# A change to a kernel

A Trainium2 kernel in Tile for eight cores. Each change is traced through the code before it is run; then its result is given, and at the end why.

## The inputs

From the reference program:

~~~python
D_MODEL = 1024
BATCH = 1
SEQ = 256
DEPTH = 2
N_A_LAYERS = (DEPTH + 1) // 2
N_C_LAYERS = DEPTH // 2
D_FF = 4 * D_MODEL
EPS = 1e-6
NEG = -1e30
CONV_WIDTH = D_MODEL // 2
CONV_GROUPS = 8
CONV_K = 3
MLA_HEADS = 8
MLA_NOPE = 64
MLA_ROPE = 32
MLA_V = 64
MLA_KV_RANK = 256
MLA_Q_RANK = 3 * MLA_KV_RANK
ROPE_THETA = 10000.0
MLA_Q_BLOCK = 128
A_IN = 3 * CONV_WIDTH + MLA_Q_RANK + MLA_KV_RANK + MLA_ROPE
A_MIX = CONV_WIDTH + MLA_HEADS * MLA_V
NSA_HEADS = 16
NSA_GROUPS = 4
NSA_REP = NSA_HEADS // NSA_GROUPS
NSA_DH = 64
CMP_LEN = 32
CMP_STRIDE = 16
SLC_LEN = 64
N_SEL = 16
WINDOW = 512
NSA_Q_BLOCK = 32
FORCE_BONUS = 1e4
KV_W = NSA_GROUPS * NSA_DH
C_MIX = NSA_HEADS * NSA_DH
C_IN = C_MIX + 6 * KV_W + 3 * NSA_HEADS
kernel_name = "hybrid_shortconv_mla_nsa_trunk"
_drawn_inputs = setup_float32
def setup_float32(seed: int = 0) -> dict:
    key = jax.random.key(0)
    ks = jax.random.split(key, 24)
    nA, nC, D = N_A_LAYERS, N_C_LAYERS, D_MODEL
    gain = lambda k, shape: 1.0 + _normal(k, shape, 0.05)
    return {
        "x": _normal(ks[0], (BATCH, SEQ, D), 1.0),
        "norm_mix_pre": gain(ks[1], (DEPTH, D)),
        "norm_mix_post": gain(ks[2], (DEPTH, D)),
        "norm_mlp_pre": gain(ks[3], (DEPTH, D)),
        "norm_mlp_post": gain(ks[4], (DEPTH, D)),
        "mlp_w1": _normal(ks[5], (DEPTH, D, D_FF), D ** -0.5),
        "mlp_w2": _normal(ks[6], (DEPTH, D_FF, D), D_FF ** -0.5),
        "a_w_in": _normal(ks[7], (nA, D, A_IN), D ** -0.5),
        "a_conv_w": _normal(ks[8], (nA, CONV_K, CONV_WIDTH), CONV_K ** -0.5),
        "a_q_norm": gain(ks[9], (nA, MLA_Q_RANK)),
        "a_w_q_up": _normal(ks[10], (nA, MLA_Q_RANK, MLA_HEADS * (MLA_NOPE + MLA_ROPE)), MLA_Q_RANK ** -0.5),
        "a_kv_norm": gain(ks[11], (nA, MLA_KV_RANK)),
        "a_w_kv_up": _normal(ks[12], (nA, MLA_KV_RANK, MLA_HEADS * (MLA_NOPE + MLA_V)), MLA_KV_RANK ** -0.5),
        "a_w_out": _normal(ks[13], (nA, A_MIX, D), A_MIX ** -0.5),
        "c_w_in": _normal(ks[14], (nC, D, C_IN), D ** -0.5),
        "c_cmp_pe_k": _normal(ks[15], (nC, CMP_LEN, NSA_DH), 0.1),
        "c_cmp_w1_k": _normal(ks[16], (nC, CMP_LEN, NSA_DH, NSA_DH), (CMP_LEN * NSA_DH) ** -0.5),
        "c_cmp_w2_k": _normal(ks[17], (nC, NSA_DH, NSA_DH), NSA_DH ** -0.5),
        "c_cmp_pe_v": _normal(ks[18], (nC, CMP_LEN, NSA_DH), 0.1),
        "c_cmp_w1_v": _normal(ks[19], (nC, CMP_LEN, NSA_DH, NSA_DH), (CMP_LEN * NSA_DH) ** -0.5),
        "c_cmp_w2_v": _normal(ks[20], (nC, NSA_DH, NSA_DH), NSA_DH ** -0.5),
        "c_w_out": _normal(ks[21], (nC, C_MIX, D), C_MIX ** -0.5),
    }
def setup_float32(seed=0):
    import zlib
    import numpy as np
    out = dict(_drawn_inputs(seed))
    spreads = {}
    factors = {'a_q_norm': 7.798, 'a_kv_norm': 4.996, 'c_cmp_pe_k': 8.0}
    for name, (base, spread) in spreads.items():
        noise = np.random.default_rng([zlib.crc32(name.encode()), seed]).standard_normal(out[name].shape)
        drawn = base * np.exp(spread * noise) if base else spread * noise
        out[name] = __import__('jax').numpy.asarray(drawn.astype(out[name].dtype))
    for name, factor in factors.items():
        out[name] = (out[name] * factor).astype(out[name].dtype)
    return out
def setup_inputs():
    return {k: jnp.asarray(v).astype(jnp.bfloat16) for k, v in setup_float32(0).items()}
~~~

## The kernel

This version passes the check below. Parts that the changes do not touch are left out, as marked.

~~~python
import math
import numpy as np
import ml_dtypes
import concourse.bass as bass
from concourse import mybir
A8 = ("core_a", "core_b", "hbm")
BF = mybir.dt.bfloat16
F32 = mybir.dt.float32
ACT = mybir.ActivationFunctionType
ALU = mybir.AluOpType
AX = mybir.AxisListType
GROUPS = [list(range(8))]
EPS = 1e-6
STAGE = 4
def input_shard_spec():
    return {
        "mlp_w1": (None, None, A8),
        "mlp_w2": (None, A8, None),
        "a_conv_w": (None, None, A8),
        "a_w_q_up": (None, None, A8),
        "a_w_kv_up": (None, None, A8),
        "c_w_out": (None, A8, None),
    }
def consts():
    bf = ml_dtypes.bfloat16
    f = np.float32
    P = np.arange(128)[:, None]
# ... lines 28 to 61 left out
    has = np.stack([(np.arange(128) >= 31), np.ones(128)], 1).astype(f)
    blkj = (P // 32 == np.arange(4)[None, :]).astype(f)
# ... lines 64 to 74 left out
    def __init__(self, tile):
        self.t, self.o = tile, 0
    def take(self, n):
        self.o += n
        return self.t[:, self.o - n:self.o]
def kernel(tc, ins, outs):
# ... lines 81 to 89 left out
    ENG = mybir.EngineType
    ENG = mybir.EngineType
    with tc.sbuf_pool(name="w", bufs=1) as wp, tc.sbuf_pool(name="act", bufs=2) as sp, \
            tc.psum_pool(name="ps", bufs=1) as pp, \
            tc.manual_schedule(engines={ENG.PE, ENG.Activation, ENG.DVE, ENG.SP, ENG.Pool}):
        NB = {"ps": 3, "s": 4, "w": 1}
        def ps(dt=F32, tag="ps"):
            return pp.tile([128, 512 if dt == F32 else 1024], dt, name=tag, tag=tag, bufs=NB[tag])
        def wt(shape, dt, name):
            return wp.tile(shape, dt, name=name)
        mm = nc.tensor.matmul
        act = nc.scalar.activation
        V = nc.vector
        P = nc.gpsimd
        SP = nc.sync
# ... lines 105 to 114 left out
        P.affine_select(out=idt[:], in_=idt[:], compare_op=ALU.not_equal, fill=1.0, base=0, pattern=[[-1, 128]],
                        channel_multiplier=1)
        ident = idt[:]
        GL = wt([8, 128], BF, "GL")
        P.dma_start(out=GL[0:6], in_=ins["a_q_norm"][0].rearrange("(k p) -> k p", p=128))
        P.dma_start(out=GL[6:8], in_=ins["a_kv_norm"][0].rearrange("(k p) -> k p", p=128))
        convw = wt([3, 64], BF, "convw")
        P.dma_start(out=convw[:], in_=ins["a_conv_w"][0])
# ... lines 123 to 168 left out
        eps, eps8 = kc_[:, 0:1], kc_[:, 1:2]
        ones = wt([128, 128], F32, "ones")
# ... lines 171 to 182 left out
        pc = wt([128, 4, 32], BF, "pc")
        V.memset(pc[:], 0.0)
        w1bd = wt([128, 32, 128], BF, "w1bd")
        wbank = ps(tag="w")
        def warm(n):
            for _ in range(n):
                mm(wbank[:], lhsT=zer[:, 0:128], rhs=zer[:], start=True, stop=True)
        def after(dma, trigger):
            tc.add_manual_dep(dma.ins, trigger.ins.name,
                              mybir.DependencyInfo(mybir.DependencyClass.Sync, mybir.DependencyReason.DATA),
                              reason="a prefetch behind an exchange")
        class Exchange:
            def __init__(self, dsts):
                self.dsts = dsts
                self.cm = tc.collective(replica_groups=GROUPS, shared_outs=dsts, sems=len(dsts))
                self.cc = self.cm.__enter__()
            def send(self, srcs, pat):
                cc, trig, incs = self.cc, [], []
                pats = pat if isinstance(pat, list) else [pat] * len(srcs)
                for j, src in enumerate(srcs):
                    incs.append(cc.remote_dma_broadcast_einops(self.dsts[j], src, remote_sem=cc.sems[j], **pats[j]))
                    trig.append(cc.last_trigger)
                for j, dst in enumerate(self.dsts):
                    cc.wait_inc(cc.sems[j], incs[j], acquire=[dst])
                self.cm.__exit__(None, None, None)
                return trig
        def open_a2a(pieces):
            rvs = [sp.tile([128, 2, wd], BF, name="rv%d_%d" % (n, wd), bufs=1) for n, wd in enumerate(pieces)]
            return pieces, rvs, Exchange([r[:] for r in rvs])
        def open_gather(more=()):
            hg = [sp.tile([128, 8, 4, 32], BF, name="hg%d" % c) for c in range(2)]
            return hg, Exchange([h.rearrange("p r q t -> p r (q t)") for h in hg] + list(more))
        QUARTERS, THIRDS = (256, 256, 256, 256), (512, 384, 128)
        GATHER = {"repeat": "R p f -> S p R f"}
        A2A = {"rearrange": "R (S t) a f -> S (R t) a f"}
        def rpow(src_ap, shape, scale, bias, power, name):
            l_ = sp.tile(list(shape), F32, name=name + "_ln", bufs=1 if shape[1] > 4 else 2)
            act(l_[:], src_ap, ACT.Ln, scale=scale, bias=bias)
            r_ = sp.tile(list(shape), F32, name=name, bufs=1 if shape[1] > 4 else 2)
            act(r_[:], l_[:], ACT.Exp, scale=power)
            return r_, l_
        def out_proj(yT, w, fill, opened, then, gaps=()):
# ... lines 225 to 227 left out
            K = len(ks[0])
            o = 0
            where = []
            for n, wd in enumerate(pieces):
                pm = sp.tile([128, 2, wd], BF, name="pm%d_%d" % (n, wd), bufs=1)
# ... lines 233 to 265 left out
        def ssq(src, dt=F32):
            junk = sp.tile([128, 256], BF, name="junk")
            s = sp.tile([128, 1], dt, name="ss" + str(dt)[-4:])
            with nc.allow_low_precision(reason="four quarter sums, added up in float32 by the PE"):
                act(junk[:], src, ACT.Square, accum_out=s[:])
            return s
        def ssq_blk(src, bank=None):
            s = ssq(src, BF)
            t = (ps() if bank is None else bank)[:, 320:321]
            mm(t, lhsT=blk, rhs=s[:], start=True, stop=True, skip_group_check=True)
            return t
        def post_norm(m, x, gpost, bias, ggp=None, xgp=None, dt=F32):
# ... lines 278 to 280 left out
            if ggp is not None:
                mg = sp.tile([128, 256], BF, name="mg")
# ... lines 283 to 286 left out
            else:
                mgp = sp.tile([128, 256], F32, name="mgp")
# ... lines 289 to 294 left out
            if ggp is not None:
                dg = sp.tile([128, 128], BF, name="dgn")
# ... lines 297 to 300 left out
                hs = [sp.tile([128, 4, 32], BF, name="hs%d" % c) for c in range(2)]
                mgp = sp.tile([128, 256], F32, name="mgp")
# ... lines 303 to 309 left out
            xo = sp.tile([128, 256], dt, name="xres" + str(dt)[-4:], bufs=4)
            V.scalar_tensor_tensor(xo[:], mgp[:], rs[:], x[:], ALU.mult, ALU.add)
            return xo, hs
        def hperm(hg, k):
            return hg[k % 2][:, :, k // 2, :].rearrange("p r (a t) -> p a r t", a=2)
        def hnat(hg, k):
            return hg[k % 2][:, :, k // 2, :]
        KORD = [0, 2, 4, 6, 1, 3, 5, 7]
        def mlp_bias(x):
            t = ssq_blk(x[:])
            um = sp.tile([128, 1], F32, name="u_m")
            V.tensor_scalar(um[:], t, 1 / 1024.0, EPS, ALU.mult, ALU.add)
            b = sp.tile([128, 1], F32, name="b_m")
            V.scalar_tensor_tensor(b[:], um[:], EPS, um[:], ALU.mult, ALU.mult)
            return b
        def mlp(l, hg, side, fill, opened, then, gaps=()):
            aT = sp.tile([128, 4, 256], BF, name="aT")
            for m0 in (0, 2):
# ... lines 328 to 334 left out
                for j in range(2):
                    m = m0 + j
                    r = sp.tile([128, 256], BF, name="relu")
# ... lines 338 to 344 left out
        exL = Exchange([latg[:], ssg.rearrange("p j f -> p (j f)")])
        warm(6)
        xh = wt([128, 8, 256], BF, "xh")
        pts = [ps(BF, tag="s") for _ in range(4)]
        def transpose_x(i):
            for k in range(8):
                o = (k % 2) * 256 + i * 128
                nc.tensor.transpose(pts[k // 2][:, o:o + 128], xn[:, i, k * 128:(k + 1) * 128], ident)
        transpose_x(0)
        transpose_x(1)
# ... lines 355 to 358 left out
        gm1 = wt([128, 8], F32, "gm1")
        V.tensor_scalar(gm1[:], pg[:, 0:8], -1.0, None, ALU.add)
        wide = lambda g, a, b: g[:, a:b].unsqueeze(2).broadcast_to([128, b - a, 128])
        wd = wt([128, 8, 128], BF, "wd")
        P.tensor_mul(wd[:, 4:8], w1t[:, 4:8], wide(gm1, 4, 8))
        ssx = wt([128, 2], F32, "ssx")
        junkx = wt([128, 1024], BF, "junkx")
        for i in range(2):
            act(junkx[:], xn[:, i], ACT.Square, accum_out=ssx[:, i:i + 1])
        for kk, cp in enumerate((V.tensor_copy, nc.scalar.copy, V.tensor_copy, nc.scalar.copy)):
            cp(xh[:, 2 * kk:2 * kk + 2].rearrange("p k f -> p (k f)"), pts[kk][:, 0:512])
        V.tensor_mul(wd[:, 0:4], w1t[:, 0:4], wide(gm1, 0, 4))
        V.tensor_copy(w3t[:, :, 96:112], w3t[:, :, 80:96])
        V.tensor_copy(w3t[:, :, 112:128], w3t[:, :, 64:80])
        act(w3t[:, 7], w3t[:, 7], ACT.Copy, scale=g8[:, 7:8])
        pgl, T1 = ps(), ps()
        for j in range(16):
# ... lines 376 to 387 left out
        for j, sx_ in enumerate((sxf, sxl)):
            for i in range(2):
                V.tensor_scalar(dgx[:, j, i, i * 128:(i + 1) * 128], ident, sx_[:, i:i + 1], None, ALU.mult)
        lat = wt([128, 256], BF, "lat")
        act(lat[:], T1[:, 0:256], ACT.Copy, scale=gainf[:])
        sq1 = wt([128, 256], BF, "sq1")
        act(sq1[:], T1[:, 0:256], ACT.Square)
        V.tensor_mul(w3t[:, 0:7], w3t[:, 0:7], wide(g8, 0, 7))
        prb, T3 = ps(), ps()
        for j in range(4):
            mm(prb[:, 0:256], lhsT=onesb[:], rhs=dgx[:, j // 2, j % 2], start=j == 0, stop=j == 3)
        prk = ps(tag="s")
        prow2 = prk[0:2, 256:384]
# ... lines 401 to 408 left out
        after(SP.dma_start(out=w2t[:, :, 64:128], in_=wa[:, :, bass.ds(pid_s * 64, 64)]), tl[1])
# ... lines 410 to 416 left out
        def load_m1(l):
            s = ins["mlp_w1"][l].rearrange("(k p) c -> p k c", p=128)
            return [SP.dma_start(out=m1[l][:, j * 4:j * 4 + 4], in_=s[:, j * 4:j * 4 + 4]) for j in range(2)]
        def load_m2(l, j):
            s = ins["mlp_w2"][l].rearrange("(k p) c -> p k c", p=128)
            return SP.dma_start(out=m2[l][:, j * 2:j * 2 + 2], in_=s[:, j * 2:j * 2 + 2])
# ... lines 423 to 428 left out
        for i in range(2):
            mm(prk[0:64, i * 128:(i + 1) * 128], lhsT=epo[:], rhs=dgx[:, 0, i, i * 128:(i + 1) * 128], start=i == 0,
               stop=False, skip_group_check=True)
        rbc, lbc = rpow(prb[:, 0:256], [128, 256], 1 / 1024.0, eps, -0.5, "rbc")
        rc = wt([128, 256], F32, "rc")
        V.tensor_mul(rc[64:128], rbc[64:128], cs[64:128])
        V.tensor_copy(wq[:, :, 96:112], wq[:, :, 80:96])
        V.tensor_copy(wq[:, :, 112:128], wq[:, :, 64:80])
        kp = wt([128, 256], F32, "kp")
        V.scalar_tensor_tensor(kp[64:128], T3[64:128, 0:256], 8.0 ** 0.5, rc[64:128], ALU.mult, ALU.mult)
        rbc2 = wt([64, 256], F32, "rbc2")
        act(rbc2[:], lbc[0:64], ACT.Exp, scale=-1.0)
        hv = wt([64, 256], F32, "hv")
        nc.scalar.copy(hv[:], T3[0:64, 0:256])
        convf = wt([64, 3], F32, "convf")
        V.tensor_copy(convf[:], pgl[0:64, 1:4])
        epsu = wt([128, 2, 2], F32, "epsu")
        V.tensor_scalar(epsu[:, :, 0], ssx[:], 768 * EPS / 1024.0, 768 * EPS * EPS, ALU.mult, ALU.add)
        V.tensor_scalar(epsu[:, :, 1], ssx[:], EPS / 1024.0, EPS * EPS, ALU.mult, ALU.add)
        kT = wt([128, 256], F32, "kT")
        V.tensor_add(kT[64:96], kp[64:96], kp[96:128])
        V.tensor_add(kT[96:128], kp[64:96], kp[96:128])
        s = ps(tag="s")
        mm(s[:, 0:384], lhsT=ident, rhs=tri2[:], start=True, stop=False, skip_group_check=True)
        warm(2)
        pq, pkk = ps(), ps()
        for i in range(2):
            for j in range(2):
                mm(prk[0:64, i * 128:(i + 1) * 128], lhsT=selkv[:, i * 64:(i + 1) * 64], rhs=ssg[:, j], start=False,
                   stop=j == 1, skip_group_check=True)
        for r in range(6):
            mm(pq[:, 0:256], lhsT=wq[:, r], rhs=latg[:, r], start=r == 0, stop=r == 5)
        for r in range(2):
            mm(pkk[0:64, 0:256], lhsT=wkv[:, r, 0:64], rhs=latg[:, 6 + r], start=r == 0, stop=r == 1)
# ... lines 463 to 466 left out
        qT = wt([128, 256], F32, "qT")
        rkb, _ = rpow(prk[0:64, 0:256], [64, 256], 0.125, eps8[0:64], -0.5, "rkb")
        V.tensor_mul(qT[64:128], pq[64:128, 0:256], cs[64:128])
        nc.scalar.copy(qT[0:64], pq[0:64, 0:256])
        V.tensor_mul(kT[0:64], pkk[0:64, 0:256], rkb[:])
        rt4 = wt([128, 2, 2], F32, "rt4")
        V.tensor_add(rt4[:], prt[:, 0:4].rearrange("p (i j) -> p i j", j=2), epsu[:])
        rtl = wt([128, 2, 2], F32, "rtl")
        act(rtl[:], rt4[:], ACT.Ln)
        rtok = wt([128, 2, 2], F32, "rtok")
        act(rtok[:], rtl[:], ACT.Exp, scale=-0.5)
        pv = ps()
        for i in range(2):
            for r in range(2):
                mm(pv[:, i * 64:(i + 1) * 64], lhsT=latg[:, 6 + r, i * 128:(i + 1) * 128], rhs=wkv[:, r, 64:128],
                   start=r == 0, stop=r == 1)
        mm(s[:, 0:256], lhsT=qT[:, 128:256], rhs=kT[:, 0:256], start=False, stop=True, skip_group_check=True)
        mm(s[:, 256:384], lhsT=qT[:, 0:128], rhs=kT[:, 0:128], start=False, stop=True, skip_group_check=True)
        T2 = [ps(tag="s"), ps()]
        for o in (0, 1):
            for k in range(8):
                mm(T2[o][64 * o:64 * o + 64, 0:256], lhsT=w2t[:, k, 64 * o:64 * o + 64], rhs=xh[:, k], start=k == 0, stop=k == 7)
        nm = wt([128, 2], F32, "nmA")
        V.reduce_max(nm[:, 1:2], s[:, 0:256], AX.X, negate=True)
        V.reduce_max(nm[:, 0:1], s[:, 256:384], AX.X, negate=True)
        nb = wt([128, 2], F32, "nbA")
        V.tensor_mul(nb[:], nm[:], rtok[:, :, 0])
        prA = wt([128, 384], BF, "prA")
        smA = wt([128, 2], F32, "smA")
        for i, sl_ in ((1, slice(0, 256)), (0, slice(256, 384))):
            act(prA[:, sl_], s[:, sl_], ACT.Exp, bias=nb[:, i:i + 1], scale=rtok[:, i, 0:1], accum_out=smA[:, i:i + 1])
        gbc = wt([128, 256], F32, "gbc")
        nc.scalar.copy(gbc[64:128], T2[1][64:128, 0:256])
# ... lines 500 to 502 left out
        for i in range(2):
            V.tensor_scalar(vA[:, i], pv[:, i * 64:(i + 1) * 64], rtok[:, i, 1:2], None, ALU.mult)
        ca = wt([64, 256], F32, "ca")
        V.tensor_mul(ca[:], T2[0][0:64, 0:256], rbc2[:])
        f = wt([128, 2], F32, "fA")
        def prob_scale(i, sl_):
            V.tensor_scalar(prA[:, sl_], prA[:, sl_], f[:, i:i + 1], None, ALU.mult)
        V.reciprocal(f[:, 1:2], smA[:, 1:2])
        V.tensor_mul(u[:, 2:258], hv[:], ca[:])
        prob_scale(1, slice(0, 256))
        V.reciprocal(f[:, 0:1], smA[:, 0:1])
        cv = wt([128, 256], F32, "cv")
        V.tensor_scalar(cv[0:64], u[:, 2:258], convf[:, 2:3], None, ALU.mult)
        prob_scale(0, slice(256, 384))
        V.scalar_tensor_tensor(cv[0:64], u[:, 1:257], convf[:, 1:2], cv[0:64], ALU.mult, ALU.add)
        def transpose_p(pr1, pr0, pt):
            nc.tensor.transpose(pt[:, 128:256], pr1[:, 0:128], ident)
            nc.tensor.transpose(pt[:, 256:384], pr1[:, 128:256], ident)
            nc.tensor.transpose(pt[:, 0:128], pr0, ident)
        warm(1)
        ptA = ps(BF, tag="s")
        transpose_p(prA, prA[:, 256:384], ptA)
        pT = wt([128, 384], BF, "pTA")
        nc.scalar.copy(pT[:], ptA[:, 0:384])
        warm(1)
        cv2 = wt([128, 256], F32, "cv2")
        V.scalar_tensor_tensor(cv2[64:128], u[:, 0:256], convf[:, 0:1], cv[0:64], ALU.mult, ALU.add)
        py = ps()
        mm(py[0:64, 0:256], lhsT=vA[:, 0], rhs=pT[:, 0:256], start=True, stop=False, skip_group_check=True)
        mm(py[0:64, 128:256], lhsT=vA[:, 1], rhs=pT[:, 256:384], start=False, stop=True, skip_group_check=True)
        yA = wt([128, 2, 8, 16], BF, "yA")
        nat = lambda ap: ap.rearrange("p (s a t) -> p s a t", s=8, a=2)
        yAn = yA.rearrange("p a s t -> p s a t")
        nc.scalar.copy(yAn[0:64], nat(py[0:64, 0:256]))
        V.tensor_mul(yAn[64:128], nat(gbr[64:128]), nat(cv2[64:128]))
        warm(1)
        yAf = yA.rearrange("p a s t -> p a (s t)")
        x0 = wt([128, 256], F32, "x0")
        gains = {}
        wc = ins["c_w_in"][0].rearrange("(k p) c -> p k c", p=128)
        def gain_tile(j, l, name, eng):
            p = ps()
            mm(p[:, 0:256], lhsT=e4[0:4, :], rhs=nr[:, j, l], start=True, stop=True)
            g = wt([128, 256], F32, name)
            if eng is V:
                V.tensor_copy(g[:], p[:, 0:256])
            else:
                nc.scalar.copy(g[:], p[:, 0:256])
            gains[name] = g
        def gg(a, b, name):
            g = wt([128, 256], F32, name)
            V.tensor_mul(g[:], gains[a][:], gains[b][:])
            gains[name] = g
        def gained(x, g):
            t = sp.tile([128, 256], BF, name="xgp")
            V.tensor_mul(t[:], x[:], gains[g][:])
            return t
# ... lines 560 to 562 left out
        mask = sC.take(416)
        has = sC.take(2)
        blkj = sC.take(4)
        half = sC.take(2)
        bhi = wt([128, 2, 416], BF, "bhi")
        blo = wt([128, 2, 416], BF, "blo")
        def bias_sum(h):
            hold["bt"] = sp.tile([128, 416], F32, name="bt")
            V.scalar_tensor_tensor(hold["bt"][:], dist, slop[:, h:h + 1], mask, ALU.mult, ALU.add)
        def bias_split(h):
            V.tensor_copy(bhi[:, h], hold["bt"][:])
            V.tensor_sub(blo[:, h], hold["bt"][:], bhi[:, h])
        def fillA(trig):
            after(load_m2(0, 1), trig[-1])
            V.tensor_copy(x0[:], xs[:])
            gain_tile(2, 0, "mlppre0", nc.scalar)
            gain_tile(1, 0, "mixpost0", nc.scalar)
            hold["xgp"] = gained(x0, "mlppre0")
            gg("mixpost0", "mlppre0", "gg1")
            bias_sum(0)
            warm(4)
        mo, (hg, exB) = out_proj(lambda i: [(yAf[:, i], 0)], lambda k: wo, fillA, exA, open_gather)
        P.memset(w1bd[:], 0.0)
        wc = ins["c_w_in"][0].rearrange("(k p) c -> p k c", p=128)
        cq = wt([128, 8, 128], BF, "cq")
        ckv = wt([128, 8, 128], BF, "ckv")
        ksw = wt([128, 8, 128], BF, "ksw")
        wvg = wt([128, 8, 134], BF, "wvg")
        wg = wt([128, 8, 48], BF, "wg")
        pid_p = nc.gpsimd.partition_id()
        grp = pid_s // 2
        KV = lambda j: bass.ds(grp * 64 + (1024 + 256 * j), 64)
        x1, hs = post_norm(mo, x0, gains["mixpost0"], eps, gains["gg1"], hold["xgp"])
        hflat = lambda hs: [h.rearrange("p q t -> p (q t)") for h in hs]
        tB = exB.send(hflat(hs), GATHER)
# ... lines 598 to 601 left out
        after(SP.dma_start(out=ckv[:, :, 0:64], in_=wc[:, :, KV(0)]), tB[1])
        SP.dma_start(out=ckv[:, :, 64:128], in_=wc[:, :, KV(1)])
        SP.dma_start(out=cq[:], in_=wc[:, :, bass.ds(pid_s * 128, 128)])
        SP.dma_start(out=wg[:], in_=wc[:, :, 2560:2608])
        SP.dma_start(out=ksw[:, :, 0:64], in_=wc[:, :, KV(2)])
        SP.dma_start(out=ksw[:, :, 64:128], in_=wc[:, :, KV(4)])
        SP.dma_start(out=w1bd[0:64, :, 0:64], in_=ins["c_cmp_w1_k"][0].rearrange("l d e -> d l e"))
        SP.dma_start(out=w1bd[64:128, :, 64:128], in_=ins["c_cmp_w1_v"][0].rearrange("l d e -> d l e"))
        SP.dma_start(out=pe32[:, 0:64], in_=ins["c_cmp_pe_k"][0])
        SP.dma_start(out=pe32[:, 64:128], in_=ins["c_cmp_pe_v"][0])
        P.tensor_copy(wvg[:, :, 128:134].rearrange("p k (b h) -> p k b h", h=2),
                      wg.rearrange("p k (b c) -> p k b c", b=3)[:, :, :, bass.ds(pid_p * 2, 2)])
        warm(4)
        b1 = mlp_bias(x1)
        gain_tile(0, 1, "cpre", nc.scalar)
        gain_tile(3, 0, "mlppost0", V)
        xgp = gained(x1, "cpre")
        gg("mlppost0", "cpre", "gg2")
        warm(3)
        bias_split(0)
        bias_sum(1)
        bias_split(1)
        kcv = wt([128, 18, 16], BF, "kcv")
        def fillM0(trig):
            after(SP.dma_start(out=wvg[:, :, 0:64], in_=wc[:, :, KV(3)]), trig[-1])
            SP.dma_start(out=wvg[:, :, 64:128], in_=wc[:, :, KV(5)])
            ppe = ps(BF)
            nc.tensor.transpose(ppe[:, 0:32], pe32[:], ident[0:32, 0:32])
            V.tensor_copy(kcv[:, 0:18:17], ppe[:, 0:32].rearrange("p (o l) -> p o l", o=2))
            for _ in range(2):
                SB.append(ps(tag="s"))
                SA.append(ps(tag="s"))
            for j, t in enumerate((bhi, blo)):
                for b in range(2):
                    mm(SB[b][:], lhsT=ident, rhs=t[:, :, 0:256], start=j == 0, stop=False, skip_group_check=True)
                    mm(SA[b][:, 0:256], lhsT=ident, rhs=t[:, :, 256:384], start=j == 0, stop=False, skip_group_check=True)
                mm(SA[0][:, 256:320], lhsT=ident, rhs=t[:, :, 384:416].rearrange("p h (i n) -> p i h n", i=2),
                   start=False, stop=False, skip_group_check=True)
        SB, SA = [], []
        srow = wt([1, 2, 32], BF, "srow")
        sall = wt([1, 8, 2, 32], BF, "sall")
        mo, (hgC, exC) = mlp(0, hg, lambda m: None, fillM0, exM,
                             lambda: open_gather([sall.rearrange("p r j t -> p r (j t)")]))
        hg = hgC
        x2, hs = post_norm(mo, x1, gains["mlppost0"], b1[:], gains["gg2"], xgp)
        warm(4)
        s2 = ssq(x2[:])
        prow = ps()
        mm(prow[0:1, 0:32], lhsT=s2[:], rhs=ind32, start=True, stop=True)
        warm(3)
        V.tensor_copy(srow[:, 0], prow[0:1, 0:32])
        V.tensor_sub(srow[:, 1], prow[0:1, 0:32], srow[:, 0])
        tC = exC.send(hflat(hs) + [srow.rearrange("p j t -> p (j t)")], GATHER)
        exC = open_a2a(QUARTERS)
        after(SP.dma_start(out=w2kv[0:64, 0:64], in_=ins["c_cmp_w2_k"][0]), tC[2])
        SP.dma_start(out=w2kv[0:64, 64:128], in_=ins["c_cmp_w2_k"][0])
        SP.dma_start(out=w2kv[64:128, 0:64], in_=ins["c_cmp_w2_v"][0])
        SP.dma_start(out=wco[:], in_=ins["c_w_out"][0])
        load_m1(1)
        load_m2(1, 0)
        load_m2(1, 1)
        sc = SA[0][:, 256:320]
        pkc, pq, prb = ps(), ps(), ps()
        def projc(w, p, c):
            for k in KORD[c * 4:c * 4 + 4]:
                mm(p[:, 0:256], lhsT=w[:, k], rhs=hnat(hg, k), start=k == 0, stop=k == 7)
        projc(ckv, pkc, 0)
        projc(cq, pq, 0)
        for j in range(2):
            mm(prb[:, 0:256], lhsT=onesb[0:1, :], rhs=sall[:, :, j, :], start=j == 0, stop=j == 1)
        rb, _ = rpow(prb[:, 0:256], [128, 256], 1 / 1024.0, eps, -0.5, "rb")
        projc(cq, pq, 1)
        projc(ckv, pkc, 1)
        hn = [wt([128, 4, 8, 32], BF, "hn%d" % c) for c in range(2)]
        for c in range(2):
            V.tensor_copy(hn[c].rearrange("p q r t -> p r q t"), hg[c][:])
        q1 = wt([128, 256], BF, "q1")
        V.scalar_tensor_tensor(q1[:], pq[:, 0:256], 0.125, rb[:, 0:256], ALU.mult, ALU.mult)
        pks = ps()
        for k in KORD:
            mm(pks[:, 0:256], lhsT=ksw[:, k], rhs=hnat(hg, k), start=k == 0, stop=k == 7)
        q2 = wt([128, 256], BF, "q2")
        V.tensor_copy(q2[0:64], q1[64:128])
        V.tensor_copy(q2[64:128], q1[0:64])
        V.tensor_mul(kcv[:, 1:17].rearrange("p n l -> p (n l)"), pkc[:, 0:256], rb[:, 0:256])
        ks = wt([128, 256], BF, "ks")
        V.tensor_mul(ks[:], pks[:, 0:256], rb[:, 0:256])
        prc = ps()
        for i in range(2):
            mm(prc[:, i:i + 1], lhsT=rb[0:1, i * 128:(i + 1) * 128], rhs=ones[0:1, 0:1], start=True, stop=True)
        rcl = wt([128, 2], F32, "rcl")
        V.tensor_copy(rcl[:], prc[:, 0:2])
        nrcl = wt([128, 2], F32, "nrcl")
        V.tensor_scalar(nrcl[:], rcl[:], -1.0, None, ALU.mult)
        pvg = ps()
        for i in range(2):
            for k in KORD:
                mm(pvg[:, i * 134:(i + 1) * 134],
                   lhsT=hn[k % 2][:, k // 2, i * 4:(i + 1) * 4].rearrange("p r t -> p (r t)"),
                   rhs=wvg[:, k], start=k == 0, stop=k == 7)
        def scores(b):
            rows = slice(64 * b, 64 * b + 64)
            for h in range(2):
                qq = q1 if h == b else q2
                mm(SB[b][:, h * 256:h * 256 + 256], lhsT=qq[rows, 128:256], rhs=ks[rows, 0:256],
                   start=False, stop=True, skip_group_check=True)
            for h in range(2):
                qq = q1 if h == b else q2
                mm(SA[b][:, h * 128:(h + 1) * 128], lhsT=qq[rows, 0:128], rhs=ks[rows, 0:128],
                   start=False, stop=True, skip_group_check=True)
        scores(0)
        scores(1)
        phd = ps()
        for l in range(32):
            o = l // 16
            mm(phd[:, o:o + 16], lhsT=w1bd[:, l], rhs=kcv[:, 2 * o:2 * o + 16, l % 16], start=l == 0, stop=l == 31,
               skip_group_check=True)
        warm(4)
        vC = wt([128, 2, 128], BF, "vC")
        ge = wt([128, 2, 3, 2], F32, "ge")
        for i in range(2):
            V.tensor_scalar(ge[:, i].rearrange("p b h -> p (b h)"), pvg[:, i * 134 + 128:i * 134 + 134], nrcl[:, i:i + 1], 80.0,
                            ALU.mult, ALU.min)
        act(ge[:], ge[:], ACT.Exp)
        nmx = wt([128, 2, 2, 2], F32, "nmx")
        smx = wt([128, 2, 2, 2], F32, "smx")
        pr = [[wt([128, 2, 128], BF, "p0_%d" % b), wt([128, 2, 256], BF, "p1_%d" % b)] for b in range(2)]
        def max1(b, i):
            S = (SB[b][:] if i else SA[b][:, 0:256]).rearrange("p (h k) -> p h k", h=2)
            V.reduce_max(nmx[:, b, i], S, AX.X, negate=True)
        fx = [wt([128, 2, 2], F32, "fx%d" % b) for b in range(2)]
        def scale(b, i, h):
            V.tensor_scalar(pr[b][i][:, h], pr[b][i][:, h], fx[b][:, i, h:h + 1], None, ALU.mult)
        pTs = {}
        ptb = {}
        def transp(b, h):
            ptb[b, h] = ps(BF, tag="s")
            transpose_p(pr[b][1][:, h], pr[b][0][:, h], ptb[b, h])
            pTs[b, h] = wt([128, 384], BF, "pT%d%d" % (b, h))
        def copy_t(b, h, eng):
            if eng is V:
                V.tensor_copy(pTs[b, h][:], ptb[b, h][:, 0:384])
            else:
                eng.copy(pTs[b, h][:], ptb[b, h][:, 0:384])
        def exp1(b, i, h):
            n = 256 if i else 128
            act(pr[b][i][:, h], (SB[b] if i else SA[b])[:, h * n:(h + 1) * n], ACT.Exp, bias=nmx[:, b, i, h:h + 1],
                accum_out=smx[:, b, i, h:h + 1])
        gel = wt([128, 2, 3, 2], F32, "gel")
        P.tensor_scalar(gel[:], ge[:], 1.0, None, ALU.add)
        max1(0, 1)
        max1(0, 0)
        exp1(0, 1, 0)
        exp1(0, 1, 1)
        exp1(0, 0, 0)
        pe2 = wt([128, 2], F32, "pe2")
        V.tensor_copy(pe2[:], phd[:, 0:17:16])
        hasg = wt([128, 2, 2], F32, "hasg")
        V.reciprocal(hasg[:], gel[:, :, 0, :])
        hx = wt([128, 15], F32, "hx")
        V.tensor_scalar(hx[:], phd[:, 1:16], pe2[:, 0:1], pe2[:, 1:2], ALU.add, ALU.add)
        V.tensor_mul(hasg[:], hasg[:], has.unsqueeze(2).broadcast_to([128, 2, 2]))
        h2 = wt([128, 15], F32, "h2")
        V.tensor_mul(h2[:], hx[:], hx[:])
        max1(1, 0)
        V.scalar_tensor_tensor(h2[:], h2[:], 1 / 0.044715, hx[:], ALU.add, ALU.mult)
        V.tensor_scalar(h2[:], h2[:], -1100.0, None, ALU.max)
        he = wt([128, 15], F32, "he")
        act(he[:], h2[:], ACT.Exp, scale=-2.0 * 0.044715 * math.sqrt(2.0 / math.pi))
        exp1(0, 0, 1)
        max1(1, 1)
        exp1(1, 0, 0)
        exp1(1, 0, 1)
        exp1(1, 1, 0)
        exp1(1, 1, 1)
        V.tensor_scalar(he[:], he[:], 1.0, None, ALU.add)
        V.tensor_mul(fx[0][:], smx[:, 0], gel[:, :, 1, :])
        V.reciprocal(he[:], he[:])
        V.reciprocal(fx[0][:], fx[0][:])
        V.tensor_mul(hd4[:, :, 0:15], hx[:].unsqueeze(1).broadcast_to([128, 4, 15]),
                     he[:].unsqueeze(1).broadcast_to([128, 4, 15]))
        pcc = ps()
        mm(pcc[:, 0:16], lhsT=w2kv[0:64, :], rhs=hd4[0:64, 0, 0:16], start=True, stop=True)
        pvc = ps()
        mm(pvc[:, 0:64], lhsT=hd4[64:128].rearrange("p j n -> p (j n)"), rhs=w2kv[64:128, 0:64], start=True, stop=True)
        warm(1)
        scale(0, 1, 0)
        kcT = wt([128, 2, 16], BF, "kcT")
        V.tensor_mul(kcT[:], pcc[:, 0:16].unsqueeze(1).broadcast_to([128, 2, 16]), half.unsqueeze(2).broadcast_to([128, 2, 16]))
        for i in range(2):
            mm(sc[:, i * 32:i * 32 + 32], lhsT=q1[:, i * 128:(i + 1) * 128], rhs=kcT.rearrange("p h n -> p (h n)"),
               start=False, stop=True, skip_group_check=True)
        scale(0, 0, 0)
        scv = sc.rearrange("p (j n) -> p j n", n=16)
        nmc = wt([128, 4], F32, "nmc")
        V.reduce_max(nmc[:], scv, AX.X)
        scale(0, 1, 1)
        sx = wt([128, 4, 16], F32, "sx")
        V.tensor_sub(sx[:], scv, nmc[:].unsqueeze(2).broadcast_to([128, 4, 16]))
        ex = wt([128, 4, 16], F32, "ex")
        act(ex[:], sx[:], ACT.Exp)
        scale(0, 0, 1)
        transp(0, 0)
        transp(0, 1)
        for i in range(2):
            act(vC[:, i], pvg[:, i * 134:i * 134 + 128], ACT.Copy, scale=rcl[:, i:i + 1])
        V.tensor_mul(fx[1][:], smx[:, 1], gel[:, :, 2, :])
        sc4 = wt([128, 4], F32, "sc4")
        V.reduce_sum(sc4[:], ex[:], AX.X)
        V.reciprocal(fx[1][:], fx[1][:])
        V.reciprocal(sc4[:], sc4[:])
        scale(1, 1, 0)
        fc = wt([128, 4], F32, "fc")
        V.tensor_mul(fc[:], hasg.rearrange("p i h -> p (i h)"), sc4[:])
        scale(1, 0, 0)
        V.tensor_mul(pc[:, :, 0:16], ex[:], fc[:].unsqueeze(2).broadcast_to([128, 4, 16]))
        scale(1, 1, 1)
        scale(1, 0, 1)
        copy_t(0, 0, V)
        copy_t(0, 1, nc.scalar)
        vc4 = wt([128, 4, 64], BF, "vc4")
        pct = ps(BF)
        nc.tensor.transpose(pct[:, 0:128], pc.rearrange("p j n -> p (j n)"), ident)
        warm(1)
        pcT = wt([128, 128], BF, "pcT")
        transp(1, 0)
        transp(1, 1)
        V.tensor_mul(vc4[:], pvc[:, 0:64].unsqueeze(1).broadcast_to([128, 4, 64]), blkj.unsqueeze(2).broadcast_to([128, 4, 64]))
        copy_t(1, 0, V)
        copy_t(1, 1, nc.scalar)
        V.tensor_copy(pcT[:], pct[:, 0:128])
        py = ps()
        for b in range(2):
            for h in range(2):
                o = py[h * 64:h * 64 + 64, 0:256]
                pT = pTs[b, h]
                mm(o, lhsT=vC[:, 0, b * 64:b * 64 + 64], rhs=pT[:, 0:256], start=b == 0, stop=False, skip_group_check=True)
                mm(o[:, 128:256], lhsT=vC[:, 1, b * 64:b * 64 + 64], rhs=pT[:, 256:384], start=False, stop=False,
                   skip_group_check=True)
        for h in range(2):
            for i in range(2):
                j = i * 2 + h
                mm(py[h * 64:h * 64 + 64, i * 128:(i + 1) * 128], lhsT=vc4[:, j], rhs=pcT[:],
                   start=False, stop=True, skip_group_check=True)
        warm(1)
        yC = wt([128, 2, 8, 16], BF, "yC")
        nc.scalar.copy(yC.rearrange("p a s t -> p s a t"), nat(py[:, 0:256]))
        yCf = yC.rearrange("p a s t -> p a (s t)")
        def fillC(trig):
            gain_tile(2, 1, "mlppre1", nc.scalar)
            gain_tile(1, 1, "mixpost1", nc.scalar)
            hold["xgp"] = gained(x2, "mlppre1")
            gg("mixpost1", "mlppre1", "gg3")
            warm(4)
        mo, (hg, exB) = out_proj(lambda i: [(yCf[:, i], 0)], lambda k: wco, fillC, exC, open_gather)
        x3, hs = post_norm(mo, x2, gains["mixpost1"], eps, gains["gg3"], hold["xgp"])
        exB.send(hflat(hs), GATHER)
        exM = open_a2a(THIRDS)
        warm(2)
        b3 = mlp_bias(x3)
        gain_tile(3, 1, "mlppost1", nc.scalar)
        warm(2)
        xg = [wt([128, 8, 256], BF, "xog%d" % c) for c in range(2)]
        hv2 = [slice(0, 64), slice(64, 128)]
        mo, exO = mlp(1, hg, lambda m: None, lambda trig: warm(1), exM,
                      lambda: Exchange([xg[c][hv2[c]] for c in range(2)]), {1: 1, 2: 3})
        xo, _ = post_norm(mo, x3, gains["mlppost1"], b3[:], dt=BF)
# ... lines 869 to 876 left out
~~~

## The check

Each version is built for the chip and then run in the instruction-level simulator with its race detector on. The run must end, and the outputs must be finite and agree with the reference within bounds. A version can fail by a data race, a semaphore race, a deadlock, NaN or inf, wrong values, a read of memory that it has not written, or a refusal by the build. The simulator fills memory that was never written with NaN and refuses most reads of bytes that still belong to an earlier tile. Tile gives a tile its slot at its first write; tiles of one tag take their slots in the order in which the code first writes them, while other ready work may be reordered; a deadlock over slots is found when the kernel is built.

## Change 1, to the kernel above

~~~diff
--- before.py
+++ after.py
@@ -635,7 +635,7 @@
                 for b in range(2):
                     mm(SB[b][:], lhsT=ident, rhs=t[:, :, 0:256], start=j == 0, stop=False, skip_group_check=True)
                     mm(SA[b][:, 0:256], lhsT=ident, rhs=t[:, :, 256:384], start=j == 0, stop=False, skip_group_check=True)
-                mm(SA[0][:, 256:320], lhsT=ident, rhs=t[:, :, 384:416].rearrange("p h (i n) -> p i h n", i=2),
+                mm(SA[1][:, 256:320], lhsT=ident, rhs=t[:, :, 384:416].rearrange("p h (i n) -> p i h n", i=2),
                    start=False, stop=False, skip_group_check=True)
         SB, SA = [], []
         srow = wt([1, 2, 32], BF, "srow")
@@ -660,45 +660,37 @@
         load_m1(1)
         load_m2(1, 0)
         load_m2(1, 1)
-        sc = SA[0][:, 256:320]
-        pkc, pq, prb = ps(), ps(), ps()
+        sc = SA[1][:, 256:320]
+        pq, prb, pkc = ps(), ps(), ps()
         def projc(w, p, c):
             for k in KORD[c * 4:c * 4 + 4]:
                 mm(p[:, 0:256], lhsT=w[:, k], rhs=hnat(hg, k), start=k == 0, stop=k == 7)
+        projc(cq, pq, 0)
         projc(ckv, pkc, 0)
-        projc(cq, pq, 0)
         for j in range(2):
             mm(prb[:, 0:256], lhsT=onesb[0:1, :], rhs=sall[:, :, j, :], start=j == 0, stop=j == 1)
-        rb, _ = rpow(prb[:, 0:256], [128, 256], 1 / 1024.0, eps, -0.5, "rb")
         projc(cq, pq, 1)
         projc(ckv, pkc, 1)
+        rb, _ = rpow(prb[:, 0:256], [128, 256], 1 / 1024.0, eps, -0.5, "rb")
         hn = [wt([128, 4, 8, 32], BF, "hn%d" % c) for c in range(2)]
         for c in range(2):
             V.tensor_copy(hn[c].rearrange("p q r t -> p r q t"), hg[c][:])
         q1 = wt([128, 256], BF, "q1")
         V.scalar_tensor_tensor(q1[:], pq[:, 0:256], 0.125, rb[:, 0:256], ALU.mult, ALU.mult)
+        V.tensor_mul(kcv[:, 1:17].rearrange("p n l -> p (n l)"), pkc[:, 0:256], rb[:, 0:256])
+        q2 = wt([128, 256], BF, "q2")
+        V.tensor_copy(q2[0:64], q1[64:128])
+        V.tensor_copy(q2[64:128], q1[0:64])
         pks = ps()
         for k in KORD:
             mm(pks[:, 0:256], lhsT=ksw[:, k], rhs=hnat(hg, k), start=k == 0, stop=k == 7)
-        q2 = wt([128, 256], BF, "q2")
-        V.tensor_copy(q2[0:64], q1[64:128])
-        V.tensor_copy(q2[64:128], q1[0:64])
-        V.tensor_mul(kcv[:, 1:17].rearrange("p n l -> p (n l)"), pkc[:, 0:256], rb[:, 0:256])
         ks = wt([128, 256], BF, "ks")
         V.tensor_mul(ks[:], pks[:, 0:256], rb[:, 0:256])
-        prc = ps()
-        for i in range(2):
-            mm(prc[:, i:i + 1], lhsT=rb[0:1, i * 128:(i + 1) * 128], rhs=ones[0:1, 0:1], start=True, stop=True)
-        rcl = wt([128, 2], F32, "rcl")
-        V.tensor_copy(rcl[:], prc[:, 0:2])
-        nrcl = wt([128, 2], F32, "nrcl")
-        V.tensor_scalar(nrcl[:], rcl[:], -1.0, None, ALU.mult)
-        pvg = ps()
-        for i in range(2):
-            for k in KORD:
-                mm(pvg[:, i * 134:(i + 1) * 134],
-                   lhsT=hn[k % 2][:, k // 2, i * 4:(i + 1) * 4].rearrange("p r t -> p (r t)"),
-                   rhs=wvg[:, k], start=k == 0, stop=k == 7)
+        phd = ps()
+        for l in range(32):
+            o = l // 16
+            mm(phd[:, o:o + 16], lhsT=w1bd[:, l], rhs=kcv[:, 2 * o:2 * o + 16, l % 16], start=l == 0, stop=l == 31,
+               skip_group_check=True)
         def scores(b):
             rows = slice(64 * b, 64 * b + 64)
             for h in range(2):
@@ -711,29 +703,32 @@
                    start=False, stop=True, skip_group_check=True)
         scores(0)
         scores(1)
-        phd = ps()
-        for l in range(32):
-            o = l // 16
-            mm(phd[:, o:o + 16], lhsT=w1bd[:, l], rhs=kcv[:, 2 * o:2 * o + 16, l % 16], start=l == 0, stop=l == 31,
-               skip_group_check=True)
-        warm(4)
-        vC = wt([128, 2, 128], BF, "vC")
-        ge = wt([128, 2, 3, 2], F32, "ge")
-        for i in range(2):
-            V.tensor_scalar(ge[:, i].rearrange("p b h -> p (b h)"), pvg[:, i * 134 + 128:i * 134 + 134], nrcl[:, i:i + 1], 80.0,
-                            ALU.mult, ALU.min)
-        act(ge[:], ge[:], ACT.Exp)
+        prc = ps()
+        for i in range(2):
+            mm(prc[:, i:i + 1], lhsT=rb[0:1, i * 128:(i + 1) * 128], rhs=ones[0:1, 0:1], start=True, stop=True)
+        pvg = ps()
+        for i in range(2):
+            for k in KORD:
+                mm(pvg[:, i * 134:(i + 1) * 134],
+                   lhsT=hn[k % 2][:, k // 2, i * 4:(i + 1) * 4].rearrange("p r t -> p (r t)"),
+                   rhs=wvg[:, k], start=k == 0, stop=k == 7)
         nmx = wt([128, 2, 2, 2], F32, "nmx")
         smx = wt([128, 2, 2, 2], F32, "smx")
         pr = [[wt([128, 2, 128], BF, "p0_%d" % b), wt([128, 2, 256], BF, "p1_%d" % b)] for b in range(2)]
-        def max1(b, i):
+        def max1(b, i, h=None):
             S = (SB[b][:] if i else SA[b][:, 0:256]).rearrange("p (h k) -> p h k", h=2)
-            V.reduce_max(nmx[:, b, i], S, AX.X, negate=True)
-        fx = [wt([128, 2, 2], F32, "fx%d" % b) for b in range(2)]
-        def scale(b, i, h):
-            V.tensor_scalar(pr[b][i][:, h], pr[b][i][:, h], fx[b][:, i, h:h + 1], None, ALU.mult)
-        pTs = {}
-        ptb = {}
+            if h is None:
+                V.reduce_max(nmx[:, b, i], S, AX.X, negate=True)
+            else:
+                V.reduce_max(nmx[:, b, i, h:h + 1], S[:, h], AX.X, negate=True)
+        def exp1(b, i, h):
+            n = 256 if i else 128
+            act(pr[b][i][:, h], (SB[b] if i else SA[b])[:, h * n:(h + 1) * n], ACT.Exp, bias=nmx[:, b, i, h:h + 1],
+                accum_out=smx[:, b, i, h:h + 1])
+        fx = wt([128, 2, 2, 2], F32, "fx")
+        def scale(b, i, h, eng=V):
+            eng.tensor_scalar(pr[b][i][:, h], pr[b][i][:, h], fx[:, b, i, h:h + 1], None, ALU.mult)
+        pTs, ptb = {}, {}
         def transp(b, h):
             ptb[b, h] = ps(BF, tag="s")
             transpose_p(pr[b][1][:, h], pr[b][0][:, h], ptb[b, h])
@@ -743,41 +738,38 @@
                 V.tensor_copy(pTs[b, h][:], ptb[b, h][:, 0:384])
             else:
                 eng.copy(pTs[b, h][:], ptb[b, h][:, 0:384])
-        def exp1(b, i, h):
-            n = 256 if i else 128
-            act(pr[b][i][:, h], (SB[b] if i else SA[b])[:, h * n:(h + 1) * n], ACT.Exp, bias=nmx[:, b, i, h:h + 1],
-                accum_out=smx[:, b, i, h:h + 1])
-        gel = wt([128, 2, 3, 2], F32, "gel")
-        P.tensor_scalar(gel[:], ge[:], 1.0, None, ALU.add)
-        max1(0, 1)
+        hx, h2, he = wt([128, 15], F32, "hx"), wt([128, 15], F32, "h2"), wt([128, 15], F32, "he")
+        pe2 = wt([128, 2], F32, "pe2")
+        V.tensor_copy(pe2[:], phd[:, 0:17:16])
+        max1(0, 1, 0)
+        V.tensor_scalar(hx[:], phd[:, 1:16], pe2[:, 0:1], pe2[:, 1:2], ALU.add, ALU.add)
+        max1(0, 1, 1)
+        V.tensor_mul(h2[:], hx[:], hx[:])
         max1(0, 0)
+        V.scalar_tensor_tensor(h2[:], h2[:], 1 / 0.044715, hx[:], ALU.add, ALU.mult)
+        rcl = wt([128, 2], F32, "rcl")
+        V.tensor_copy(rcl[:], prc[:, 0:2])
+        V.tensor_scalar(h2[:], h2[:], -1100.0, None, ALU.max)
+        nrcl = wt([128, 2], F32, "nrcl")
+        V.tensor_scalar(nrcl[:], rcl[:], -1.0, None, ALU.mult)
+        max1(1, 1)
         exp1(0, 1, 0)
         exp1(0, 1, 1)
         exp1(0, 0, 0)
-        pe2 = wt([128, 2], F32, "pe2")
-        V.tensor_copy(pe2[:], phd[:, 0:17:16])
-        hasg = wt([128, 2, 2], F32, "hasg")
-        V.reciprocal(hasg[:], gel[:, :, 0, :])
-        hx = wt([128, 15], F32, "hx")
-        V.tensor_scalar(hx[:], phd[:, 1:16], pe2[:, 0:1], pe2[:, 1:2], ALU.add, ALU.add)
-        V.tensor_mul(hasg[:], hasg[:], has.unsqueeze(2).broadcast_to([128, 2, 2]))
-        h2 = wt([128, 15], F32, "h2")
-        V.tensor_mul(h2[:], hx[:], hx[:])
-        max1(1, 0)
-        V.scalar_tensor_tensor(h2[:], h2[:], 1 / 0.044715, hx[:], ALU.add, ALU.mult)
-        V.tensor_scalar(h2[:], h2[:], -1100.0, None, ALU.max)
-        he = wt([128, 15], F32, "he")
         act(he[:], h2[:], ACT.Exp, scale=-2.0 * 0.044715 * math.sqrt(2.0 / math.pi))
         exp1(0, 0, 1)
-        max1(1, 1)
-        exp1(1, 0, 0)
-        exp1(1, 0, 1)
+        V.tensor_scalar(he[:], he[:], 1.0, None, ALU.add)
+        ge = wt([128, 2, 3, 2], F32, "ge")
+        for i in range(2):
+            V.tensor_scalar(ge[:, i].rearrange("p b h -> p (b h)"), pvg[:, i * 134 + 128:i * 134 + 134], nrcl[:, i:i + 1], 80.0,
+                            ALU.mult, ALU.min)
+        act(ge[:], ge[:], ACT.Exp)
         exp1(1, 1, 0)
         exp1(1, 1, 1)
-        V.tensor_scalar(he[:], he[:], 1.0, None, ALU.add)
-        V.tensor_mul(fx[0][:], smx[:, 0], gel[:, :, 1, :])
+        gel = wt([128, 2, 3, 2], F32, "gel")
+        P.tensor_scalar(gel[:], ge[:], 1.0, None, ALU.add)
         V.reciprocal(he[:], he[:])
-        V.reciprocal(fx[0][:], fx[0][:])
+        max1(1, 0)
         V.tensor_mul(hd4[:, :, 0:15], hx[:].unsqueeze(1).broadcast_to([128, 4, 15]),
                      he[:].unsqueeze(1).broadcast_to([128, 4, 15]))
         pcc = ps()
@@ -785,64 +777,76 @@
         pvc = ps()
         mm(pvc[:, 0:64], lhsT=hd4[64:128].rearrange("p j n -> p (j n)"), rhs=w2kv[64:128, 0:64], start=True, stop=True)
         warm(1)
-        scale(0, 1, 0)
+        V.tensor_mul(fx[:, 0], smx[:, 0], gel[:, :, 1, :])
+        hasg = wt([128, 2, 2], F32, "hasg")
+        V.reciprocal(hasg[:], gel[:, :, 0, :])
+        V.reciprocal(fx[:, 0], fx[:, 0])
         kcT = wt([128, 2, 16], BF, "kcT")
         V.tensor_mul(kcT[:], pcc[:, 0:16].unsqueeze(1).broadcast_to([128, 2, 16]), half.unsqueeze(2).broadcast_to([128, 2, 16]))
         for i in range(2):
             mm(sc[:, i * 32:i * 32 + 32], lhsT=q1[:, i * 128:(i + 1) * 128], rhs=kcT.rearrange("p h n -> p (h n)"),
                start=False, stop=True, skip_group_check=True)
-        scale(0, 0, 0)
+        scale(0, 0, 0, P)
+        scale(0, 0, 1, P)
+        scale(0, 1, 0)
+        V.tensor_mul(hasg[:], hasg[:], has.unsqueeze(2).broadcast_to([128, 2, 2]))
+        vcS = wt([128, 64], BF, "vcS")
+        V.tensor_copy(vcS[:], pvc[:, 0:64])
         scv = sc.rearrange("p (j n) -> p j n", n=16)
         nmc = wt([128, 4], F32, "nmc")
         V.reduce_max(nmc[:], scv, AX.X)
         scale(0, 1, 1)
         sx = wt([128, 4, 16], F32, "sx")
         V.tensor_sub(sx[:], scv, nmc[:].unsqueeze(2).broadcast_to([128, 4, 16]))
+        exp1(1, 0, 0)
         ex = wt([128, 4, 16], F32, "ex")
         act(ex[:], sx[:], ACT.Exp)
-        scale(0, 0, 1)
+        exp1(1, 0, 1)
+        vC = wt([128, 2, 128], BF, "vC")
+        for i in range(2):
+            act(vC[:, i], pvg[:, i * 134:i * 134 + 128], ACT.Copy, scale=rcl[:, i:i + 1])
+        V.tensor_mul(fx[:, 1, 1], smx[:, 1, 1], gel[:, 1, 2])
+        warm(1)
         transp(0, 0)
         transp(0, 1)
-        for i in range(2):
-            act(vC[:, i], pvg[:, i * 134:i * 134 + 128], ACT.Copy, scale=rcl[:, i:i + 1])
-        V.tensor_mul(fx[1][:], smx[:, 1], gel[:, :, 2, :])
+        V.reciprocal(fx[:, 1, 1], fx[:, 1, 1])
         sc4 = wt([128, 4], F32, "sc4")
         V.reduce_sum(sc4[:], ex[:], AX.X)
-        V.reciprocal(fx[1][:], fx[1][:])
+        scale(1, 1, 0)
         V.reciprocal(sc4[:], sc4[:])
-        scale(1, 1, 0)
+        V.tensor_mul(fx[:, 1, 0], smx[:, 1, 0], gel[:, 0, 2])
         fc = wt([128, 4], F32, "fc")
         V.tensor_mul(fc[:], hasg.rearrange("p i h -> p (i h)"), sc4[:])
+        V.reciprocal(fx[:, 1, 0], fx[:, 1, 0])
+        scale(1, 1, 1)
+        V.tensor_mul(pc[:, :, 0:16], ex[:], fc[:].unsqueeze(2).broadcast_to([128, 4, 16]))
         scale(1, 0, 0)
-        V.tensor_mul(pc[:, :, 0:16], ex[:], fc[:].unsqueeze(2).broadcast_to([128, 4, 16]))
-        scale(1, 1, 1)
         scale(1, 0, 1)
         copy_t(0, 0, V)
         copy_t(0, 1, nc.scalar)
-        vc4 = wt([128, 4, 64], BF, "vc4")
         pct = ps(BF)
         nc.tensor.transpose(pct[:, 0:128], pc.rearrange("p j n -> p (j n)"), ident)
-        warm(1)
         pcT = wt([128, 128], BF, "pcT")
         transp(1, 0)
         transp(1, 1)
-        V.tensor_mul(vc4[:], pvc[:, 0:64].unsqueeze(1).broadcast_to([128, 4, 64]), blkj.unsqueeze(2).broadcast_to([128, 4, 64]))
+        V.tensor_copy(pcT[:], pct[:, 0:128])
         copy_t(1, 0, V)
         copy_t(1, 1, nc.scalar)
-        V.tensor_copy(pcT[:], pct[:, 0:128])
         py = ps()
-        for b in range(2):
+        def pv_b(b):
             for h in range(2):
                 o = py[h * 64:h * 64 + 64, 0:256]
                 pT = pTs[b, h]
                 mm(o, lhsT=vC[:, 0, b * 64:b * 64 + 64], rhs=pT[:, 0:256], start=b == 0, stop=False, skip_group_check=True)
-                mm(o[:, 128:256], lhsT=vC[:, 1, b * 64:b * 64 + 64], rhs=pT[:, 256:384], start=False, stop=False,
+                mm(o[:, 128:256], lhsT=vC[:, 1, b * 64:b * 64 + 64], rhs=pT[:, 256:384], start=False, stop=b == 1,
                    skip_group_check=True)
+        pv_b(0)
         for h in range(2):
             for i in range(2):
                 j = i * 2 + h
-                mm(py[h * 64:h * 64 + 64, i * 128:(i + 1) * 128], lhsT=vc4[:, j], rhs=pcT[:],
-                   start=False, stop=True, skip_group_check=True)
+                mm(py[h * 64:h * 64 + 64, i * 128:(i + 1) * 128], lhsT=vcS[32 * j:32 * j + 32], rhs=pcT[32 * j:32 * j + 32],
+                   start=False, stop=False, skip_group_check=True)
+        pv_b(1)
         warm(1)
         yC = wt([128, 2, 8, 16], BF, "yC")
         nc.scalar.copy(yC.rearrange("p a s t -> p s a t"), nat(py[:, 0:256]))
~~~

### Trace

1. Hunks in order.
- fillM0: the compressed-score bias goes to `SA[1][:, 256:320]` instead of `SA[0]`.
- Projections: `sc` becomes `SA[1]`; first writes of tag "ps" become pq, prb, pkc; `rpow` moves below `projc`; the `kcv` product moves up; `phd` moves before `scores`, `prc` and `pvg` after.
- `max1` gains `h`; `fx` becomes one `[128,2,2,2]` tile; `scale` gains an engine.
- The softmax and gelu order on DVE and ACT changes; `ge`, `gel`, `rcl`, `nrcl` move down.
- `scale(0,0,*)` goes to Pool; `vcS` `[128,64]` replaces `vc4`; `fx[:,1,1]` and `fx[:,1,0]` are formed separately.
- Output: `pv_b(0)`, four matmuls on 32-row slices of `vcS` and `pcT`, `pv_b(1)`, all into `py`.

2. Bias bank. For j=0, b=1, `SA[1][:, 0:256]` is written with start=True, which clears the bits of the whole bank. The `SA[1][:, 256:320]` matmul follows with start=False, finds its bits clear and overwrites. At j=1 `SA[1][:, 0:256]` has start=False, so nothing is cleared and the `blo` parts add. `scores(1)` and the `sc` matmul also have start=False. The sum is bias plus score, as `sc = SA[1][:, 256:320]` requires.

3. Does the shared SA[1] bank collide between engines? Order in the code: `max1(1, 0)` on DVE, two `sc` matmuls on PE, `V.reduce_max(nmc[:], scv, AX.X)`, `V.tensor_sub(sx[:], scv, ...)`, then `exp1(1, 0, 0)` and `exp1(1, 0, 1)` on ACT. All are accesses of one tile, and Tile orders two engines in one bank of a tensor. ACT waits for the subtraction, which depends on PE and earlier DVE work, so this is ordered and not circular.

4. Slots of "ps" (three): pq, prb, pkc, pks, phd, prc, pvg, pcc, pvc, pct, py.
- pks takes prb's slot after the Ln. `q1` needs `rb`, whose Ln reads prb once its two matmuls are done; no later PE work is needed.
- phd can take pq's after `q1`, and prc pkc's after the `kcv` product; both readers precede.
- pvg takes pks's after `ks`. pcc takes phd's after `hx`, pvc takes prc's after the `rcl` copy; both are earlier on DVE than `hd4`.
- pct can take pvg's after the `vC` reads or pcc's after `kcT`; py can take pvc's after `vcS`. Every release is reached before the PE needs it.

5. Slots of "s" (four): SB[0], SA[0], SB[1], SA[1]. The first two transposes need SB[0] and SA[0] released by `exp1(0,1,*)` and `exp1(0,0,*)`, earlier on ACT. The last two need SB[1] and SA[1], released by `exp1(1,1,*)` and `exp1(1,0,1)`. ACT's `ex` needs `sx`, which needs `kcT`, `pcc`, `hd4` and `he`; ACT wrote `he` before. No cycle appears.

6. Names and first reads. `nrcl` and `rcl` are written before `ge`. `act(he[:], h2[:], ...)` follows the clamp of `h2`. `gel` on Pool follows the Exp of `ge`. `pe2` precedes `hx`. phd columns 0:16 (l=0..15) and 1:17 (l=16..31) are unchanged, and `kcv` 1:17 is filled above it; columns 0 and 17 came from fillM0.

7. Head-wise maxima. `S[:, h]` is `[128,256]` and the output `nmx[:, b, i, h:h+1]` is `[128,1]`. `max1(0,1,0)` and `max1(0,1,1)` fill both heads; the other three calls fill the pairs (0,0), (1,1), (1,0). Each precedes its `exp1`.

8. Normalisers. `fx[:, 0]` has axes (i,h), equal to `smx[:, 0]` and `gel[:, :, 1, :]`. `fx[:, 1, 1]` uses `gel[:, 1, 2]`, i=1 of the third gate; `fx[:, 1, 0]` uses `gel[:, 0, 2]`. Each reciprocal precedes its `scale`: `scale(1,1,0)` and `scale(1,1,1)` read only `fx[:,1,1]`; `scale(1,0,*)` follow the reciprocal of `fx[:,1,0]`. Pool's two scales touch only SBUF tiles `pr[0][0]` and `fx`, which GpSimd may access; `transp(0,*)` reads `pr[0][0]` too and so waits.

9. Arithmetic of `vcS`. `pvc` holds row 32j+n, since `hd4` is flattened as (j n) to 128 rows, and `pc` `[128,4,32]` transposes to the same rows. Before, `vc4[:, j]` kept rows 32j..32j+31 through `blkj`; the slice `[32 * j:32 * j + 32]` picks the same terms. Unused rows meet zeros from the `pc` memset; the fill of `hd4` columns 15 and up is left out, but its values entered the masked product before as well. The sums agree.

10. Flags in `py`. `pv_b(0)` starts h=0 on partitions 0-63 and h=1 on 64-127, different quadrants; every later matmul has start=False. Bits of columns 0:256 are set, so the accumulation is right if the writes land one after another.

11. Do they land so? The four added matmuls are (h,i,j) = (0,0,0), (0,1,2), (1,0,1), (1,1,3). K is 32, so their row positions are 0, 64, 32 and 96; these starts are legal by the Trainium skill's tensor engine page. Outputs for h=0 are `py[0:64, 0:128]` from row tile 0 and `py[0:64, 128:256]` from row tile 64: same bank, same quadrants 0-1, disjoint columns. For h=1, row tiles 32 and 96 write the same bank in quadrants 2-3.

12. Does anything separate j=0 and j=2? They are consecutive on the PE queue, with no semaphore, other engine or other matmul between them. The Trainium skill's tensor engine page says that matmuls in distinct row groups run concurrently, starting about 4 ns apart. Its PSUM page says that different row tiles must not access one bank at the same time, that software must keep them apart, and that disjoint columns still collide. Tile gives two PE instructions queue order only, and its safety has an exception exactly here: two PE writes from different row tiles into one bank, for which giving each row tile its own PSUM tile is one cure. Program order therefore does not close it.

13. Was this avoided elsewhere? `scores(b)` reads rows 64b..64b+63 and writes only `SB[b]` and `SA[b]`, one row tile per bank. `pcc` reads rows 0-63 and `pvc` rows 64-127, in separate tiles. The removed `vc4` matmuls used all 128 rows, so they had no row tiling. The four new matmuls are the printed place where unequal row tiles are adjacent in one bank.

14. Remaining places: `exp1(1,0,*)` and the `vC` copies read written tiles, and `yC` reads `py` after all its matmuls. Space does not grow: `vc4` (512 bytes) gives way to `vcS` (128).

15. Steps 2 to 10 leave values, slots and first reads sound. The single fault found is the pair of row-tile writes into one `py` bank, with no wait between them. Whether the simulator's detector models this PE-with-PE case is the uncertainty. The forecast is a PSUM bank conflict, with a pass as the alternative.

Verdict before the run: it fails with a data race (chance of passing: 40 in 100).

### Result

The version failed with a data race.

~~~text
concourse.bass_interp.WorkerRaceCondition: Worker process crashed during simulation: 1 (exit code 1), 2 (exit code 1), 3 (exit code 1), 4 (exit code 1), 5 (exit code 1), 6 (exit code 1), 7 (exit code 1), 8 (exit code 1)
Worker 1 raised bass_rust.PsumBankConflict: PSUM bank conflict (core 0): PE WRITE(ps_1027) and the earlier PE WRITE(ps_1027) both use PSUM bank 7, partitions 0-31, and nothing orders them: the earlier instruction is PE instruction #685 and engine PE is only synchronized with PE instructions through #663. PSUM collision: two Tensor Engine matmuls from different row tiles (stationary operands at SBUF partitions 0 and 64, tiling mode 32x64) write the same PSUM bank quadrant (partitions 0-63 and 0-63) without ordering. The PE array runs different row tiles of one tiling mode concurrently; on trn2  [cut]
Prior Instruction I-1032 :  PE Matmult wait:S[DVE_88]>=142 out=[dt.float32@ps_1027_set:[[512, 64], [1, 128]]] in=[dt.bfloat16@pcT_1013_set:[[128, 32], [1, 128]], dt.bfloat16@vcS_970_set:[[64, 32], [1, 64]]] start_tensor_calc=False stop_tensor_calc=False tile_size=(32, 64) tile_position=(0, 0) ldweights=False  layer=timed_kernel
Current Instruction I-1033 :  PE Matmult out=[dt.float32@ps_1027_set+128:[[512, 64], [1, 128]]] in=[dt.bfloat16@pcT_1013_set+8192:[[128, 32], [1, 128]], dt.bfloat16@vcS_970_set+4096:[[64, 32], [1, 64]]] start_tensor_calc=False stop_tensor_calc=False tile_size=(32, 64) tile_position=(64, 0) ldweights=False  layer=timed_kernel
Prior Instruction Traceback:
File "kernel.py", line 847, in kernel
mm(py[h * 64:h * 64 + 64, i * 128:(i + 1) * 128], lhsT=vcS[32 * j:32 * j + 32], rhs=pcT[32 * j:32 * j + 32],
~~~

## Trying a fix

Steps 11 and 12 found this fault: I-1032 and I-1033 are j=0 and j=2, row positions 0 and 64, both writing `ps_1027`, which is `py`, in bank 7. The repair needs full-row operands, selecting each block by mask. The message is cut after "on trn2".

~~~diff
--- before.py
+++ after.py
@@ -793,4 +793,6 @@
         vcS = wt([128, 64], BF, "vcS")
         V.tensor_copy(vcS[:], pvc[:, 0:64])
+        vc4 = wt([128, 4, 64], BF, "vc4")
+        P.tensor_mul(vc4[:], vcS[:].unsqueeze(1).broadcast_to([128, 4, 64]), blkj.unsqueeze(2).broadcast_to([128, 4, 64]))
         scv = sc.rearrange("p (j n) -> p j n", n=16)
         nmc = wt([128, 4], F32, "nmc")
@@ -845,5 +847,5 @@
             for i in range(2):
                 j = i * 2 + h
-                mm(py[h * 64:h * 64 + 64, i * 128:(i + 1) * 128], lhsT=vcS[32 * j:32 * j + 32], rhs=pcT[32 * j:32 * j + 32],
+                mm(py[h * 64:h * 64 + 64, i * 128:(i + 1) * 128], lhsT=vc4[:, j], rhs=pcT[:],
                    start=False, stop=False, skip_group_check=True)
         pv_b(1)
~~~

All writes into `py` now use 128 rows, so no unequal row tiles remain there. The Pool product reads only SBUF, after `vcS` is written, and `pvc` is still released by the copy. Masking by one or zero keeps the bf16 values. Against the original kernel, `vcS` adds 128 bytes per partition beside `vc4`. The remaining risks are that space and a later fault which the race hid; both look small. Chance of passing: 88 in 100.

The patched version passed the check.

The pass confirms that full-row operands remove the reported conflict and that the added `vc4` tile fits. The patch cures the fault, since no row-tiled matmul writes `py` any more; the patched version was not run on a chip. It gives up the 32-row slices and brings back the masked product, now on Pool from `vcS`. Both pairs, h=0 and h=1, pass through the one changed matmul line, so no other place needs mending. Full-row operands are one repair, not the only one, as the sentence before the try has it: a PSUM tile of its own for each row tile would also keep the writes apart, at the cost of adding the parts together afterwards.

## Why change 1 failed

The deciding rule is on the Trainium skill's PSUM page: matmuls from different row tiles may not write one bank and quadrant at the same time, and keeping them apart is left to software. Before the change `vc4` protected these lines: `blkj` zeroed the other blocks, so each matmul contracted all 128 rows.

On a chip the failing form is harmful too: the page reports measured error 1004 at four or more columns per matmul, and these have 128. Not run on a chip here.

The trace in hindsight. The forecast was right, and steps 11 and 12, which hold, decided it. Step 1 is false in one point: pq, prb, pkc is the order of the `ps()` calls, but the first writes come in the order pq, pkc, prb, since `projc(ckv, pkc, 0)` stands before the prb matmuls. Step 4's list repeats that order, but prb's release by the Ln and pkc's by the `kcv` product both still come in time, so the verdict does not turn on it. The doubt in step 15, whether the detector models two PE writes, is settled: it does. Step 9 touched left-out `hd4` lines, without the verdict resting on them. It is also false for n=15: the `pc` memset leaves zeros only from n=16 up, since `pc[:, :, 0:16]` is written afterwards. That product is formed in the same way before the change, so the sums still agree. The h=1 pair, rows 32 and 96, was not reported, because the run stopped at the first conflict; it has the same form, and the patched version removes it too.

To carry over. When a change puts the contraction rows of matmuls with no wait between them into different row tiles, check whether their outputs share a PSUM bank and quadrant; disjoint columns and program order on the PE do not separate them.
